# A change to a kernel

A Trainium2 kernel in raw Bass. Each change is traced through the code before it is run; then its result is given, and at the end why.

## The inputs

From the reference program:

~~~python
D_MODEL = 1024
BATCH = 1
SEQ = 1024
DEPTH = 1
RET_HEADS = 4
RET_DK = 128
RET_DV = 256
RET_CHUNK = 128
NSA_HEADS = 8
NSA_KV_GROUPS = 2
NSA_GROUP_HEADS = NSA_HEADS // NSA_KV_GROUPS
NSA_DK = 64
CMP_BLOCK = 32
CMP_STRIDE = 16
CMP_HIDDEN = 256
SEL_BLOCK = 64
SEL_TOPK = 8
WINDOW = 512
D_FF = 2816
CONV_W = 3
EPS = 1e-6
NEG = -1e30
FORCE = 1e9
IN_SIZES = (RET_HEADS * RET_DK, RET_HEADS * RET_DK, RET_HEADS * RET_DV, RET_HEADS * RET_DV,
            NSA_HEADS * NSA_DK,
            NSA_KV_GROUPS * NSA_DK, NSA_KV_GROUPS * NSA_DK, NSA_KV_GROUPS * NSA_DK,
            NSA_KV_GROUPS * NSA_DK, NSA_KV_GROUPS * NSA_DK, NSA_KV_GROUPS * NSA_DK,
            3 * NSA_HEADS, D_MODEL, D_MODEL)
N_IN = sum(IN_SIZES)
_first_inputs = first_inputs
_narrow_inputs = first_inputs
D_MIX = D_MODEL
D_RWKV = D_MIX // 2
D_S5 = D_MIX - D_RWKV
RWKV_HEAD = 64
N_RWKV_HEADS = D_RWKV // RWKV_HEAD
LORA_W = 64
LORA_A = 64
LORA_G = 128
S5_CH = 16
S5_STATE = 64
def setup_inputs(seed=0):
    out = dict(first_inputs(seed))
    for name, value in second_inputs(seed + 1).items():
        if name != "x":
            out[name + "_2"] = value
    return out
def setup_inputs(seed=0):
    import zlib
    import numpy as np
    out = dict(_drawn_inputs(seed))
    spreads = {}
    factors = {'cmp_b1_v': 3.581,
     'b_ada_2': 8.0,
     'rw_w2_2': 8.0,
     'rw_a0_2': 8.0,
     'rw_a2_2': 4.957,
     'rw_k_k_2': 23.07,
     'rw_k_a_2': 7.902,
     'rw_lnx_w_2': 32.166,
     'rw_lnx_b_2': 200.0,
     's5_a_re_2': 64.0,
     's5_a_im_2': 64.0,
     's5_log_dt_2': 64.0,
     's5_b_re_2': 64.0,
     's5_b_im_2': 64.0,
     's5_c_re_2': 64.0,
     's5_c_im_2': 64.0,
     's5_b_glu_2': 28.746,
     's5_gain_2': 24.631}
    for name, (base, spread) in spreads.items():
        noise = np.random.default_rng([zlib.crc32(name.encode()), seed]).standard_normal(out[name].shape)
        drawn = base * np.exp(spread * noise) if base else spread * noise
        out[name] = __import__('jax').numpy.asarray(drawn.astype(out[name].dtype))
    for name, factor in factors.items():
        out[name] = (out[name] * factor).astype(out[name].dtype)
    return out
~~~

## The kernel

This version passes the check below. Parts that the changes do not touch are left out, as marked.

~~~python
from contextlib import ExitStack, contextmanager
import numpy as np
import concourse.bass as bass
from concourse import mybir
P = 128
F32 = mybir.dt.float32
F32R = mybir.dt.float32r
ACT = mybir.ActivationFunctionType
ALU = mybir.AluOpType
AX = mybir.AxisListType.X
S = 1024
D = 1024
KD = D // P
NT = S // P
HALF = 512
NH = S // HALF
# ... lines 17 to 19 left out
KCR, VCR, KS, VS, KW, VW, GA, GB, GATE = 28, 29, 30, 31, 32, 33, 34, 42, 50
N_PROJ = 51
GATE_COL = 4352
N_GATE = 24
RET_H, RET_DK, RET_DV = 4, 128, 256
NSA_H, NSA_G, NSA_D = 8, 2, 64
NC_PAD, N_CMP = 64, 63
CMP_LEN, CMP_STRIDE, CMP_HID = 32, 16, 256
N_BLK, SEL_K = 16, 8
N_KROWS = N_BLK + 2
WINDOW = 512
# ... lines 31 to 33 left out
ZR, ZK, ZV, ZLO, ZG, UU = 0, 4, 8, 12, 13, 14
# ... lines 35 to 44 left out
        self.retired, self.kept = [], {}
    def at(self, name, kib, shape, dtype=F32):
        return self.nc.alloc_sbuf_tensor_at(name, shape, dtype, offset=ARENA + int(kib * KB))
SEMAPHORES = 157
@contextmanager
def phase(nc, mem, names, banks=(), keep=(), drop=()):
# ... lines 51 to 62 left out
        mem.retired = [sem for n, sem in sems.items() if n not in keep] + [mem.kept.pop(n) for n in drop]
# ... lines 64 to 76 left out
def both(names):
    return " ".join(f"{n}{b}" for n in names.split() for b in range(2)) + " "
# ... lines 79 to 94 left out
def gemm(nc, mem, name, n_units, k_tiles, weight, rhs, epilogue, extra="", norm=None, first=None, then=None, after=None, keep=(), drop=()):
    order = (1, 0) if first == 1 else (0, 1)
    raw, w_hi, w_lo = ([x[b] for b in order] for x in mem.weights)
# ... lines 98 to 100 left out
    hi, lo = rhs
# ... lines 102 to 106 left out
    with phase(nc, mem, names, banks, keep, drop) as (block, s, ps):
        acc = [ps["acc0"], ps["acc1"]]
# ... lines 109 to 111 left out
        def _(sp):
            for u in range(ready_units, last_unit):
                b = u % 2
                if u >= 2 and nth(u) > 1:
                    sp.wait_ge(s[f"split_done{b}"], nth(u) - 1)
                tiles, view = (KD, then) if u == n_units else (k_tiles, weight(u))
                sp.dma_start(raw[b][:, 0:tiles, :], view).then_inc(s[f"weight_loaded{b}"], 16)
# ... lines 119 to 135 left out
        def _(pe):
            for u in range(n_units):
                b = u % 2
                if u >= ready_units:
                    pe.wait_ge(s[f"split_done{b}"], nth(u))
                if u >= 2:
                    pe.wait_ge(s[f"acc_read{b}"], u // 2)
                ready = (lambda k: norm.ready(pe, k)) if norm and u == 0 else None
                three_pass(nc, acc[b], w_hi[b], w_lo[b], hi, lo, k_tiles, ready=ready).then_inc(s[f"products_done{b}"], 1)
        epilogue(block, s, acc, ps)
def pool_high(nc, out, x, one):
    return nc.gpsimd.tensor_tensor(out, x, one.unsqueeze(2).broadcast_to(x.shape), ALU.mult)
def three_pass(nc, acc, w_hi, w_lo, hi, lo, k_tiles, w_cols=slice(0, P), ready=None):
    last = None
    for k in range(k_tiles):
        if ready:
            ready(k)
        last = tile_products(nc, acc, w_hi, w_lo, hi, lo, k, k_tiles, w_cols)
    return last
def tile_products(nc, acc, w_hi, w_lo, hi, lo, k, k_tiles, w_cols=slice(0, P), halves=NH):
# ... lines 156 to 180 left out
class FirstTiles:
    def __init__(self, nc, mem, env, ins, gain):
        self.nc, self.env, self.ins = nc, env, ins
# ... lines 184 to 186 left out
        self.square = [mem.at(f"x_square{i}", 176 + 4 * i, [P, D]) for i in range(2)]
# ... lines 188 to 201 left out
    def act_part(self, act, s, halves):
        nc, env, stats = self.nc, self.env, self.stats
        def square(i):
            act.wait_ge(s[f"x_in{i}"], 16)
            if i >= 2:
                act.wait_ge(s["inverted"], i - 1)
            nc.scalar.activation(self.square[i % 2][:], self.xin[i][:], ACT.Square, accum_out=stats[:, 0, i:i + 1]).then_inc(s["squared"], 1)
# ... lines 209 to 215 left out
        def high(i):
            act.wait_ge(s["mid_done"], 2 * i + 2)
            nc.scalar.activation(env["hi"][:, :, i * P:(i + 1) * P], self.mid[i % 2][:], ACT.Copy).then_inc(s["hi_done"], 1)
# ... lines 219 to 228 left out
    def dve_part(self, dve, s, normed, rows_ps):
        nc, env, stats = self.nc, self.env, self.stats
# ... lines 231 to 253 left out
        def low(i):
            c = slice(i * P, (i + 1) * P)
            dve.wait_ge(s["hi_done"], i + 1)
            nc.vector.tensor_tensor(env["lo"][:, :, c], self.mid[i % 2][:], env["hi"][:, :, c], ALU.subtract).then_inc(s["lo_done"], 1)
# ... lines 258 to 302 left out
def rms_programs(nc, mem, env, block, s, tot, name, at, tails, act_middle=None, ready_sums=None):
    xT, ones, ident = env["xT"], env["ones"], env["ident"]
    sq = [mem.at(f"{name}_sq{b}", at + 4 * b, [P, S]) for b in range(2)]
    sums = ready_sums or mem.at(f"{name}_sums", at + 8, [P, S])
# ... lines 307 to 331 left out
                nc.vector.tensor_copy(sums[:], sq[0][:]).then_inc(s["summed"], 1)
            else:
                dve.wait_ge(s["summed"], k)
                nc.vector.tensor_tensor(sums[:], sums[:], sq[k % 2][:], ALU.add).then_inc(s["summed"], 1)
# ... lines 336 to 357 left out
class SplitNorm:
    pool_unit = 1
    def __init__(self, nc, mem, env, name, gain=None, scale=None, shift=None, sums=None):
        self.nc, self.mem, self.env, self.name, self.gain, self.scale, self.shift = nc, mem, env, name, gain, scale, shift
        self.sums = sums
    def programs(self, block, s, tot, at, act_middle=None):
        nc, prm, xT, gain, scale, shift = self.nc, self.env["prm"], self.env["xT"], self.gain, self.scale, self.shift
        hi = self.env["hi"]
        self.s = s
        def tails(rstd, mid):
# ... lines 368 to 376 left out
            def dve_tail(dve):
                for k in range(KD):
# ... lines 379 to 382 left out
                    if gain is None:
                        nc.vector.tensor_tensor(mid[k % 2][:], xT[:, k, :], rstd, ALU.mult).then_inc(s["mid_done"], 1)
# ... lines 385 to 389 left out
    def first_low(self, dve):
        nc, hi, lo = self.nc, self.env["hi"], self.env["lo"]
        dve.wait_ge(self.s["hi_done"], 1)
        nc.vector.tensor_tensor(lo[:, 0, :], self.mid[0][:], hi[:, 0, :], ALU.subtract).then_inc(self.s["first_low"], 1)
        dve.wait_ge(self.s["first_low"], 1)
    def pool_part(self, pool):
        nc, hi, lo = self.nc, self.env["hi"], self.env["lo"]
        for k in range(1, KD):
            pool.wait_ge(self.s["hi_done"], k + 1)
            nc.gpsimd.tensor_tensor(lo[:, k, :], self.mid[k % 2][:], hi[:, k, :], ALU.subtract).then_inc(self.s["lo_done"], 1)
    def ready(self, pe, k):
# ... lines 401 to 404 left out
class TwoNorms(SplitNorm):
    SEMS = "total root_done diag_done rstd_done norm_step hi_done lo_done first_low mid_done modulated "
    def programs(self, block, s, tot, other, at):
        nc, prm, xT, hi = self.nc, self.env["prm"], self.env["xT"], self.env["hi"]
# ... lines 409 to 414 left out
        first, second = compact[:, 0:NT], compact[:, NT:2 * NT]
        self.s = s
        @block.tensor
        def _(pe):
            for j, sums in enumerate(self.sums):
                for i in range(NT):
                    last = nc.tensor.matmul(tot[:, 0, j * NT + i:j * NT + i + 1], sums[:, i * P:(i + 1) * P], ones[:, 0:1], start=True, stop=True)
            last.then_inc(s["total"], 1)
            for j, (first_tile, out) in enumerate(((NT, tot), (0, other))):
                for h in range(NH):
                    tile = first_tile + h * NT // 2
                    pe.wait_ge(s["diag_done"], (j * NH + h + 1) * NT // 2)
                    last = nc.tensor.matmul(out[:, h, :], ones[:], diag[:, tile:tile + NT // 2, :], start=True, stop=True)
                last.then_inc(s["rstd_done"], 1)
        @block.scalar
        def _(act):
            act.wait_ge(s["norm_step"], 3)
            nc.scalar.activation(compact[:], compact[:], ACT.Sqrt, scale=float(D)).then_inc(s["root_done"], 1)
            act.wait_ge(s["root_done"], 1)
            for i in [*range(NT, 2 * NT), *range(NT)]:
                nc.scalar.activation(diag[:, i, :], ident[:], ACT.Copy, scale=compact[:, i:i + 1]).then_inc(s["diag_done"], 1)
            act.wait_ge(s["ada_ready"], 2)
            for k in range(KD):
                act.wait_ge(s["mid_done"], k + 1)
                nc.scalar.activation(mid[k % 2][:], mid[k % 2][:], ACT.Identity, bias=prm[:, shift + k:shift + k + 1],
                                     scale=prm[:, scale + k:scale + k + 1]).then_inc(s["modulated"], 1)
                act.wait_ge(s["modulated"], k + 1)
                nc.scalar.activation(hi[:, k, :], mid[k % 2][:], ACT.Copy).then_inc(s["hi_done"], 1)
# ... lines 443 to 465 left out
def norm_out(nc, mem, env, name, gain, out, sums):
    xT, prm, ident, ones = env["xT"], env["prm"], env["ident"], env["ones"]
# ... lines 468 to 473 left out
    with phase(nc, mem, "gains_ready total norm_step root_done stored turned0 turned1 turned2 read0 read1 read2 ", banks) as (block, s, ps):
        tot = ps["tot"]
        @block.tensor
        def _(pe):
            for i in range(NT):
                last = nc.tensor.matmul(tot[:, i:i + 1], sums[:, i * P:(i + 1) * P], ones[:, 0:1], start=True, stop=True)
            last.then_inc(s["total"], 1)
            pe.wait_ge(s["gains_ready"], KD)
            for i in range(NT):
                b = i % TURNS
                if i >= TURNS:
                    pe.wait_ge(s[f"read{b}"], i // TURNS)
                for k in range(KD):
                    last = nc.tensor.matmul(ps[f"turn{b}"][:, k, :], xT[:, k, i * P:(i + 1) * P], diag[k][:], start=True, stop=True)
                last.then_inc(s[f"turned{b}"], 1)
        @block.vector
        def _(dve):
            for k in range(KD):
                nc.vector.tensor_scalar(diag[k][:], ident[:], prm[:, gain + k:gain + k + 1], None, ALU.mult).then_inc(s["gains_ready"], 1)
            steps = Steps(dve, s["norm_step"])
            dve.wait_ge(s["total"], 1)
            steps.link(nc.vector.tensor_scalar(compact[:], tot[:, 0:NT], 1.0 / D, EPS, ALU.mult, ALU.add))
            steps.do(nc.vector.reciprocal(compact[:], compact[:]))
            dve.wait_ge(s["root_done"], 1)
            for i in range(1, NT, 2):
                b = i % TURNS
                dve.wait_ge(s[f"turned{b}"], i // TURNS + 1)
                nc.vector.tensor_scalar(rows[i][:].rearrange("p (k f) -> p k f", k=KD), ps[f"turn{b}"][:], compact[:, i:i + 1], None,
                                        ALU.mult).then_inc(s[f"read{b}"], 1)
        @block.scalar
        def _(act):
            act.wait_ge(s["norm_step"], 2)
            nc.scalar.activation(compact[:], compact[:], ACT.Sqrt).then_inc(s["root_done"], 1)
            act.wait_ge(s["root_done"], 1)
            for i in range(0, NT, 2):
                b = i % TURNS
                act.wait_ge(s[f"turned{b}"], i // TURNS + 1)
                nc.scalar.activation(rows[i][:].rearrange("p (k f) -> p k f", k=KD), ps[f"turn{b}"][:], ACT.Copy,
                                     scale=compact[:, i:i + 1]).then_inc(s[f"read{b}"], 1)
        @block.sync
        def _(sp):
            for i in range(NT):
                sp.wait_ge(s[f"read{i % TURNS}"], i // TURNS + 1)
                sp.dma_start(o[i], rows[i][:]).then_inc(s["stored"], 16)
            sp.wait_ge(s["stored"], 16 * NT)
def residual_gemm(nc, mem, env, name, weight, rhs, k_tiles, first, sums, xsave, gate=None, norm=None):
    xT, prm = env["xT"], env["prm"]
    sq = mem.at(f"{name}_sq", 202.5, [P, S])
    def epilogue(block, s, acc, ps):
        @block.scalar
        def _(act):
            for u in range(KD):
                act.wait_ge(s[f"acc_read{u % 2}"], u // 2 + 1)
                if u < KD - 1:
                    act.dma_start(xsave[:, u, :], xT[:, u, :]).then_inc(s["x_kept"], 16)
                if u > 0:
                    act.wait_ge(s["sum_done"], u)
                nc.scalar.activation(sq[:], xT[:, u, :], ACT.Square).then_inc(s["square_done"], 1)
            act.wait_ge(s["x_kept"], 16 * (KD - 1))
        @block.vector
        def _(dve):
            def add(u):
                b, p = u % 2, u // 2
                dve.wait_ge(s[f"products_done{b}"], p + 1)
                if norm:
                    dve.wait_ge(s[f"x_back{u // 4}"], 16)
                x = xT[:, u, :].rearrange("p (h t) -> p h t", h=NH)
                if gate is None:
                    nc.vector.tensor_tensor(x, x, acc[b][:], ALU.add).then_inc(s[f"acc_read{b}"], 1)
                else:
                    nc.vector.scalar_tensor_tensor(out=x, in0=acc[b][:], scalar=prm[:, gate + u:gate + u + 1], in1=x,
                                                   op0=ALU.mult, op1=ALU.add).then_inc(s[f"acc_read{b}"], 1)
            def add_square(u):
                dve.wait_ge(s["square_done"], u + 1)
                if u == 0:
                    nc.vector.tensor_copy(sums[:], sq[:]).then_inc(s["sum_done"], 1)
                else:
                    dve.wait_ge(s["sum_done"], u)
                    nc.vector.tensor_tensor(sums[:], sums[:], sq[:], ALU.add).then_inc(s["sum_done"], 1)
            for u in range(KD):
                add(u)
                add_square(u)
    gemm(nc, mem, name, KD, k_tiles, weight, rhs, epilogue, extra="square_done sum_done x_kept ", first=first,
         norm=norm)
# ... lines 558 to 563 stand in the diff
HF = FT // 2
W_RING, G_RING, ROW_SEMS, EDGE = 8, 8, 8, 3
B11, T1_UP, B21, B22, T3_UP, T2_UP, T4_UP = range(7)
P1_, P2_, P6_, P5_, P7_, P3_, P4_ = range(7)
G_PIECE = (B11, B21, T2_UP, T1_UP, T3_UP, B22, T4_UP)
BANK_SET = (0, 1, 0, 1, 0, 1, 0)
REOPENED = (False, False, True, False, True, True, True)
TARGET = ((0, 0), (0, 0), (0, 1), (4, 1), (4, 1), (0, 1), (4, 0))
COMPLETES = (False, True, False, False, True, True, True)
N_STEP = 7 * HF
X_BACK = {10: (0, 0), 30: (0, 1), 40: (4, 1), 50: (4, 0)}
# ... lines 575 to 579 left out
def feed_forward(nc, mem, env, name, up, down, kind, norm, sums, spill, xsave, gate=None, w_ada=None):
    xT, prm, ident, ones = env["xT"], env["prm"], env["ident"], env["ones"]
    gain, scale, shift = norm
    in_sums = sums[0][1]
    h = xT
    b_hi = mem.at(f"{name}_bhi", 40, [P, PAIR_SLOTS, 4, HALF], F32R)
    b_lo = mem.at(f"{name}_blo", 96, [P, PAIR_SLOTS, 4, HALF], F32R)
    raw = [[mem.at(f"{name}_raw{q}{i}", 152 + 8 * q + 4 * i, [P, KD, P]) for i in range(2)] for q in range(2)]
# ... lines 588 to 596 left out
    if w_ada is not None:
# ... lines 598 to 605 left out
    w_hi = [mem.at(f"{name}_whi{i}", a, [P, HALF], F32R) for i, a in enumerate(w_ring)]
    w_lo = [mem.at(f"{name}_wlo{i}", a + 2, [P, HALF], F32R) for i, a in enumerate(w_ring)]
# ... lines 608 to 612 left out
    sq = [[mem.at(f"{name}_sq{i}{b}", 194 + 4 * i + 2 * b, [P, HALF]) for b in range(2)] for i in range(len(sums))]
# ... lines 614 to 620 left out
    ada_chunks = {3 + 3 * c // 2: c for c in range(6 * D // ADA_W)} if w_ada is not None else {}
    names = ("raw_in0 raw_in1 x_saved total norm_step root_done diag_low diag_high rstd_done mid_done modulated b_high b_low_v b_low_p "
# ... lines 623 to 625 left out
             "vector_step conv_done activated g_made gt_step gt_made g_stored0 g_stored1 t_stored "
             "w_high w_low g_high g_low s_step s_made uses_done bank_done down_read x_back00 x_back01 x_back10 x_back11 "
             "square_done sum_done ")
# ... lines 629 to 631 left out
    with phase(nc, mem, names, [(f"bk{i}", [P, NH, HALF], F32) for i in range(4)]) as (block, s, ps):
# ... lines 633 to 638 left out
        halves = lambda k: slice(A11_B11, A22_T4 + 1, 5) if k < 4 else slice(A12_B21, S4_B22 + 1, 3)
# ... lines 640 to 644 left out
        def _(sp):
            def load_pair(p):
# ... lines 647 to 655 left out
                for n in range(2):
                    sp.dma_start(raw[q][n][:], up(n, tile_of(p))).then_inc(s[f"raw_in{q}"], 16)
# ... lines 658 to 712 left out
            sp.dma_start(xsave[:, KD - 1, :], xT[:, KD - 1, :]).then_inc(s["x_saved"], 16)
# ... lines 714 to 725 left out
            for i in range(8, N_STEP):
# ... lines 727 to 731 left out
                if i in X_BACK:
                    k, t = X_BACK[i]
                    c = slice(t * HALF, (t + 1) * HALF)
                    sp.dma_start(xT[:, k:k + 4, c], xsave[:, k:k + 4, c]).then_inc(s[f"x_back{k // 4}{t}"], 16)
        @block.gpsimd
        def _(pool):
            def low(slot, source, count):
                pool.wait_ge(s[f"high{slot}"], count)
                nc.gpsimd.tensor_tensor(a_lo[:, slot], source, a_hi[:, slot], ALU.subtract).then_inc(s[f"low{slot}"], 1)
# ... lines 741 to 744 left out
            for k in range(1, KD, 2):
                pool.wait_ge(s["b_high"], k + 1)
                nc.gpsimd.tensor_tensor(b_lo[:, halves(k), k % 4, :], h[:, k, :].rearrange("p (h t) -> p h t", h=NH),
                                        b_hi[:, halves(k), k % 4, :], ALU.subtract).then_inc(s["b_low_p"], 1)
# ... lines 749 to 894 left out
        def _(act):
            def high(slot, source, count):
                nc.scalar.activation(a_hi[:, slot], source, ACT.Copy).then_inc(s[f"high{slot}"], 1)
# ... lines 898 to 1068 left out
            steps = Steps(dve, s["vector_step"])
# ... lines 1070 to 1269 left out
                        nc.vector.tensor_copy(total, sq[i][0][:]).then_inc(s["sum_done"], 1)
# ... lines 1271 to 1341 left out
def projections_and_retention(nc, mem, env, w_in, projT, Y, s5d, N_, selT, ocmp, then, ins):
    prm, ident, hi, lo = env["prm"], env["ident"], env["hi"], env["lo"]
    N = len(PROJ_UNITS)
# ... lines 1345 to 1349 left out
    at = 104
    raw, w_hi, w_lo = mem.weights
    stage = [mem.at(f"proj_stage{b}", at + 24 + 4 * b, [P, NH, HALF]) for b in range(2)]
# ... lines 1353 to 1404 left out
    before = mem.at("cmp_before", 196, [P, N_BLK, N_BLK])
# ... lines 1406 to 1424 left out
    with phase(nc, mem, names, banks, keep=("unit_stored0", "unit_stored1")) as (block, s, ps):
        acc = [ps["acc0"], ps["acc1"]]
# ... lines 1427 to 1938 left out
        def _(dve):
            steps = Steps(dve, s["vector_step"])
# ... lines 1941 to 1956 left out
            def gated(m):
# ... lines 1958 to 1968 left out
            def state(m):
                h, n = divmod(m, NCH)
                st = stats[m % 2]
# ... lines 1972 to 1983 left out
            def normed(m):
                q, st = m % 2, stats[m % 2]
# ... lines 1986 to 2167 left out
                nc.vector.tensor_copy(N_["gates"][:], gate_ps).then_inc(s["gates_copied"], 1)
# ... lines 2169 to 2195 left out
            def tile_rank(g):
                other = imp[:, 1, g].unsqueeze(1).broadcast_to([P, N_BLK, N_BLK])
# ... lines 2198 to 2208 left out
            def tile_output(i):
# ... lines 2210 to 2212 left out
                gates = N_["gates"][:, i, 0:NSA_H].unsqueeze(2).broadcast_to([P, NSA_H, NSA_D])
# ... lines 2214 to 2285 left out
class SplitTiles:
    pool_unit = 1
    def __init__(self, nc, x, hi, lo):
        self.nc, self.x, self.hi, self.lo = nc, x, hi, lo
    def programs(self, block, s, tot, at):
        nc, x, hi, lo = self.nc, self.x, self.hi, self.lo
        self.s = s
        @block.scalar
        def _(act):
            for k in range(KD):
                nc.scalar.activation(hi[:, k, :], x(k), ACT.Copy).then_inc(s["hi_done"], 1)
        @block.vector
        def _(dve):
            for k in range(KD):
                dve.wait_ge(s["hi_done"], k + 1)
                nc.vector.tensor_tensor(lo[:, k, :], x(k), hi[:, k, :], ALU.subtract).then_inc(s["lo_done"], 1)
    def pool_part(self, pool):
        pass
    def ready(self, pe, k):
        pe.wait_ge(self.s["lo_done"], k + 1)
def load_queries(nc, sp, qh, projT, selT, ins, h, sem):
    sp.dma_start(qh[0:NSA_D], projT[h * NSA_D + NQ * P:(h + 1) * NSA_D + NQ * P, :]).then_inc(sem, 16)
    sp.dma_start(qh[NSA_D:NSA_D + N_BLK], selT[h // 4 * N_BLK:(h // 4 + 1) * N_BLK, :]).then_inc(sem, 16)
    sp.dma_start(qh[NSA_D + N_BLK:NSA_D + N_KROWS], ins["k_alibi"][h]).then_inc(sem, 16)
def split_queries(nc, steps, one, qh, q_high, q_low):
    low, blk = slice(0, NSA_D), slice(NSA_D, NSA_D + N_KROWS)
# ... lines 2312 to 2315 left out
class SplitTilesAndKeys(SplitTiles):
# ... lines 2317 to 2320 left out
        self.N, self.projT, self.selT, self.ins = N, projT, selT, ins
        self.one = mem.one
        self.raw = [mem.at(f"nsa_kraw{j}", 168 + 8 * j, [P, NSA_G, S]) for j in range(2)]
    def programs(self, block, s, tot, at):
        super().programs(block, s, tot, at)
        nc, N, raw, projT, ins = self.nc, self.N, self.raw, self.projT, self.ins
        rows = NSA_D + N_KROWS
        low = slice(0, NSA_D)
        @block.gpsimd
        def _(pool):
            for j, t in enumerate((KS, KW)):
                k = projT[t * P:(t + 1) * P, :].rearrange("(g d) t -> d g t", d=NSA_D)
                pool.dma_start(raw[j][low], k).then_inc(s["keys_in"], 16)
                pool.dma_start(raw[j][NSA_D:rows], ins[("k_krows", "k_wrows")[j]]).then_inc(s["keys_in"], 16)
            load_queries(nc, pool, N["qh"], projT, self.selT, ins, 0, s["query_in"])
            pool.dma_start(N["edges"][:], ins["k_edges"]).then_inc(s["edges_in"], 16)
            pool.dma_start(N["eye"][:], ins["k_ident"]).then_inc(s["edges_in"], 16)
        @block.scalar
        def _(act):
            act.wait_ge(s["lo_done"], KD)
            for j, (both_parts, blk) in enumerate(((N["ks_both"], N["ks_blk"]), (N["kw_both"], N["kw_blk"]))):
                act.wait_ge(s["keys_in"], 64)
                nc.scalar.activation(both_parts[low], raw[j][low], ACT.Copy).then_inc(s["keys_high"], 1)
                nc.scalar.activation(blk[0:rows], raw[j][0:rows], ACT.Copy).then_inc(s["keys_rest"], 1)
        @block.vector
        def _(dve):
            for j, both_parts in enumerate((N["ks_both"], N["kw_both"])):
                dve.wait_ge(s["keys_high"], j + 1)
                nc.vector.tensor_tensor(both_parts[NSA_D:P], raw[j][low], both_parts[low], ALU.subtract).then_inc(s["keys_rest"], 1)
    def pool_part(self, pool):
        N, s = self.N, self.s
# ... lines 2352 to 2354 left out
        split_queries(self.nc, steps, self.one, N["qh"], N["q_high"][0][0], N["q_low"][0][0]).then_inc(s["query_split"], 1)
        load_queries(self.nc, pool, N["q_raw"][0][1], self.projT, self.selT, self.ins, 1, s["second_in"])
    def second_queries(self, pool):
        N, s = self.N, self.s
# ... lines 2359 to 2361 left out
        split_queries(self.nc, steps, self.one, N["q_raw"][0][1], N["q_high"][0][1], N["q_low"][0][1]).then_inc(s["second_split"], 1)
        pool.wait_ge(s["second_split"], 1)
        pool.wait_ge(s["edges_in"], 32)
def nsa_buffers(mem):
    return dict(
# ... lines 2367 to 2372 left out
        gates=mem.at("nsa_gates", 205.5625, [P, NT, N_GATE]),
# ... lines 2374 to 2381 left out
def nsa_attend(nc, mem, env, N, projT, selT, ocmp, then, ins):
    ident, hi, lo = env["ident"], env["hi"], env["lo"]
# ... lines 2384 to 2387 left out
    raw, w_hi, w_lo = (x[0][:, 0:4, :] for x in mem.weights)
    NP = NSA_H // 2
    names = both("scores_done max_done exp_done inverted scaled grouped group_copied o_done o_read q_in q_split")
    names += "o_in0 o_in1 o_in2 o_in3 o_in4 o_in5 o_in6 o_in7 vector_step pool_step weight_loaded weight_high weight_split"
# ... lines 2392 to 2394 left out
    first = lambda i, r: 0 if r == 0 else max(0, i - WINDOW // P)
    tiles = lambda i, r: i + 1 - first(i, r)
    GROUPS, before = [], []
    for j, (p, b, i, r) in enumerate(JOBS):
        before.append(len(GROUPS))
        for g in range(-(-tiles(i, r) // 4)):
            GROUPS.append((j, 4 * g, min(4, tiles(i, r) - 4 * g)))
    NG = len(GROUPS)
    before.append(NG)
    left = [f"{n}_stored{b}" for n in ("unit", "ya") for b in range(2)]
    with phase(nc, mem, names, banks, drop=left) as (block, s, ps):
        def groups_of(j, parity=None):
            return [n for n in range(before[j], before[j + 1]) if parity is None or n % 2 == parity]
# ... lines 2408 to 2416 stand in the diff
                        sp.wait_ge(s[f"q_split{b}"], p - 1)
                        sp.wait_ge(s[f"scores_done{b}"], PER_PAIR // 2 * (p - 1))
                    load_queries(nc, sp, q_raw[p % 2][b], projT, selT, ins, 2 * p + b, s[f"q_in{b}"])
# ... lines 2420 to 2425 stand in the diff
            def split(p, b):
                pool.wait_ge(s[f"q_in{b}"], 48 * p)
                if p > 1:
                    pool.wait_ge(s[f"scores_done{b}"], PER_PAIR // 2 * (p - 1))
                split_queries(nc, steps, mem.one, q_raw[p % 2][b], q_high[p % 2][b], q_low[p % 2][b]).then_inc(s[f"q_split{b}"], 1)
            pool.wait_ge(s["weight_loaded"], 16)
            pool_high(nc, w_hi, raw, mem.one).then_inc(s["weight_high"], 1)
            pool.wait_ge(s["weight_high"], 1)
            nc.gpsimd.tensor_tensor(w_lo, raw, w_hi, ALU.subtract).then_inc(s["weight_split"], 1)
            for p in range(1, NP):
                for b in range(2):
                    split(p, b)
        @block.tensor
        def _(pe):
            def scores(j):
# ... lines 2441 to 2444 left out
                n, f, rows = tiles(i, r) * P, first(i, r) * P, NSA_D + N_KROWS
                both_parts, high = (N["ks_both"], N["ks_blk"]) if r == 0 else (N["kw_both"], N["kw_blk"])
                q = slice(i * P, (i + 1) * P)
                for c in range(0, n, HALF):
# ... lines 2449 to 2451 left out
                    nc.tensor.matmul(out, q_low[p % 2][b][0:rows, q], high[0:rows, p // 2, k], start=True, stop=False, skip_group_check=True)
# ... lines 2453 to 2466 left out
            def values(m):
# ... lines 2468 to 2480 left out
                for t in range(tiles(i, r)):
                    end = t == tiles(i, r) - 1
                    for b in range(2):
                        last = nc.tensor.matmul(out[b], v[:, first(i, r) + t, cols], probT[(2 * m + b) % 4][:, t, :],
# ... lines 2485 to 2505 left out
        def _(act):
# ... lines 2507 to 2516 left out
            for j in range(NJ + 1):
                if j == 1:
                    for b in range(2):
                        act.wait_ge(mem.kept[f"ya_stored{b}"], 16 * (KD // 2))
# ... lines 2521 to 2526 left out
        def _(dve):
# ... lines 2528 to 2532 left out
            steps = Steps(dve, s["vector_step"])
            def weight(j):
                p, b, i, r = JOBS[j]
                dve.wait_ge(s[f"exp_done{b}"], j // 2 + 1)
                dve.wait_ge(s[f"scaled{b}"], j // 2)
                nc.vector.reciprocal(small[b][:, 2:3], small[b][:, 1:2]).then_inc(s[f"inverted{b}"], 1)
                gate = (1 + r) * NSA_H + 2 * p + b
                n = tiles(i, r) * P
                dve.wait_ge(s[f"inverted{b}"], j // 2 + 1)
                nc.vector.tensor_scalar(prob[j % 4][:, 0:n], prob[j % 4][:, 0:n], small[b][:, 2:3], N["gates"][:, i, gate:gate + 1],
                                        ALU.mult, ALU.mult).then_inc(s[f"scaled{b}"], 1)
            def output(m):
# ... lines 2545 to 2549 left out
                c = slice(i * P, (i + 1) * P)
                out = ps[f"ob{i % 2}"][:, 0:P]
                steps.link(nc.vector.tensor_copy(hi[:, p, c], out))
                nc.vector.tensor_tensor(lo[:, p, c], out, hi[:, p, c], ALU.subtract).then_inc(s[f"o_read{i % 2}"], 1)
            maxima(0)
            maxima(1)
            for j in range(NJ):
                weight(j)
                if j + 2 < NJ:
                    maxima(j + 2)
                if j > 3 and j % 2 == 0:
# ... lines 2561 to 2571 stand in the diff
        def _(act):
            def body(p, b):
                u = 2 * p + b
                act.wait_ge(s[f"acc_read{b}"], p)
# ... lines 2576 to 2611 stand in the diff
RWKV_TILES = 4
RWKV_LEVELS = 5
DECAY = float(np.exp(-0.5))
LAST_SCAN = (2, 4, 6, 7, 9, 10, 13)
RWKV_BANKS = [f"{n}{b}" for n in "XWPQ" for b in range(2)]
def rwkv_buffers(mem):
    return dict(
        lora=mem.at("rw_lora", 202.5, [P, S]),
        glo=mem.at("rw_glo", 36, [P, S]),
        wa2=mem.at("rw_wa2", 197, [P, HALF]),
# ... lines 2622 to 2634 left out
def rwkv_bank_uses():
    at, count = {}, {b: 0 for b in RWKV_BANKS}
    def use(banks, *key):
        for b in banks.split():
# ... lines 2639 to 2709 left out
def rwkv(nc, mem, env, zT, rw, ins, then, channel):
    prm, ident, hi, lo, xT = env["prm"], env["ident"], env["hi"], env["lo"], env["xT"]
    T, NL = RWKV_TILES, RWKV_LEVELS
    at = rwkv_bank_uses()
# ... lines 2714 to 2716 left out
    sq = mem.at("rw_sq", 28, [P, S])
# ... lines 2718 to 2739 left out
    halves = [slice(t * HALF, (t + 1) * HALF) for t in range(NH)]
    raw, w_hi, w_lo = (x[0] for x in mem.weights)
# ... lines 2742 to 2748 left out
    def unit_stored(eng):
        eng.wait_ge(mem.kept["unit_stored1"], 16 * (N_UNITS // 2))
    with phase(nc, mem, names, banks, drop=left) as (block, s, ps):
# ... lines 2752 to 2760 left out
        def _(sp):
# ... lines 2762 to 2764 left out
            for f in range(T):
# ... lines 2766 to 2768 left out
                if f == 1:
                    unit_stored(sp)
                    sp.wait_ge(mem.kept["rs_stored"], 16)
# ... lines 2772 to 2778 left out
            sp.dma_start(raw[:], then).then_inc(s["weight_loaded"], 16)
# ... lines 2780 to 2783 left out
        def _(pe):
            def half_products(name, f, w, x):
                for t in range(NH):
                    free(pe, f"W{t}", name, f)
                    nc.tensor.matmul(W[:, t, :], w, x[:, halves[t]], start=True, stop=True).then_inc(s[f"written_W{t}"], 1)
# ... lines 2789 to 2982 left out
            def gates(f):
# ... lines 2984 to 3155 left out
            def high(f):
                for t in range(NH):
                    taken(act, f"W{t}", "gate", f)
                nc.scalar.activation(tile_of(hi, f), Y[f % 2][:], ACT.Copy).then_inc(s["high"], 1)
# ... lines 3160 to 3264 left out
                nc.gpsimd.tensor_tensor(tile_of(lo, f), Y[f % 2][:], tile_of(hi, f), ALU.subtract).then_inc(s["low"], 1)
# ... lines 3266 to 3282 left out
            nc.gpsimd.tensor_tensor(w_lo[:], raw[:], w_hi[:], ALU.subtract).then_inc(s["weight_split"], 1)
# ... lines 3284 to 3286 left out
            st = Steps(dve, s["vector_step"])
# ... lines 3288 to 3492 left out
def projections2_and_s5(nc, mem, env, w_in2, proj2T, uperm, yperm, xsave, gated, gate_rs, s5d, sums, rw, ins):
    prm, hi, lo, xT = env["prm"], env["hi"], env["lo"], env["xT"]
    units = list(range(UU, N_PROJ2)) + [ZLO, ZG] + list(range(ZLO))
    opened = {ZLO: rw["lora"], ZG: rw["glo"]}
    N, NU, NG = N_PROJ2 + 4, N_PROJ2 - UU, 4
# ... lines 3498 to 3500 left out
    tiles_of = lambda u: NG if is_gate(u) else KD
# ... lines 3502 to 3507 left out
    sq = mem.at("glu_sq", 16, [P, S])
# ... lines 3509 to 3512 left out
    raw = [mem.at(f"proj2_raw{b}", 104 + 4 * b, [P, KD, P]) for b in range(2)]
    w_hi = [mem.at(f"proj2_whi{b}", 112 + 4 * b, [P, KD, P], F32R) for b in range(2)]
    w_lo = [mem.at(f"proj2_wlo{b}", 120 + 4 * b, [P, KD, P], F32R) for b in range(2)]
    stage = [mem.at(f"proj2_stage{b}", 128 + 4 * b, [P, S]) for b in range(2)]
# ... lines 3517 to 3539 left out
    with phase(nc, mem, names, banks, keep=("unit_stored1", "rs_stored")) as (block, s, ps):
        acc = [ps["acc0"], ps["acc1"]]
# ... lines 3542 to 3545 left out
        def unit_stored(eng, u):
# ... lines 3547 to 3583 left out
        def _(pool):
            def split(u):
# ... lines 3586 to 3602 left out
        def _(pe):
# ... lines 3604 to 3656 left out
            for u in range(2, N):
# ... lines 3658 to 3662 left out
                x_hi, x_lo = (z_hi, z_lo) if is_gate(u) else (hi, lo)
# ... lines 3664 to 3679 left out
        def _(act):
            rows = yperm.rearrange("(g o c) j m -> o j c g m", o=2, c=S5_C)
            def store(u):
# ... lines 3683 to 3712 left out
            def gate(u):
# ... lines 3714 to 3757 left out
        def _(dve):
            steps = Steps(dve, s["vector_step"])
# ... lines 3760 to 3810 left out
            def read_gate(u):
                b, p, g = u % 2, u // 2, u - GLU_SLOT
                dve.wait_ge(s[f"acc_half{b}"], p + 1)
                tt(zz[:, g, :], zz[:, g, :], gout[b][:], ALU.mult).then_inc(s[f"acc_read{b}"], 1)
                dve.wait_ge(s[f"acc_read{b}"], p + 1)
# ... lines 3816 to 3818 left out
                else:
                    steps.link(tt(sq[:], zz[:, g, :], zz[:, g, :], ALU.mult))
                    tt(gsums[:], gsums[:], sq[:], ALU.add).then_inc(s["gate_summed"], 1)
                    dve.wait_ge(s["gate_summed"], g + 1)
            def low_part(h):
                dve.wait_ge(s["z_high"], h + 1)
                tt(z_lo[:, h, :], zz[:, h, :], z_hi[:, h, :], ALU.subtract).then_inc(s["z_split"], 1)
# ... lines 3826 to 3843 left out
class GatedTiles:
# ... lines 3845 to 3847 left out
        self.nc, self.env, self.gated, self.gate_rs, self.xsave = nc, env, gated, gate_rs, xsave
        self.zz = mem.at("mix2_gated", 136, [P, 4, S])
        self.rs = mem.at("mix2_rs", 152, [P, S])
    def load(self, sp, sem):
        sp.dma_start(self.zz[:], self.gated).then_inc(sem, 16)
        sp.dma_start(self.rs[:], self.gate_rs).then_inc(sem, 16)
    def programs(self, block, s, tot, at):
        nc, prm, hi, lo, zz, rs, xT = self.nc, self.env["prm"], self.env["hi"], self.env["lo"], self.zz, self.rs, self.env["xT"]
        self.s = s
        @block.scalar
        def _(act):
            for i in range(2):
                act.dma_start(xT[:, 4 * i:4 * i + 4, :], self.xsave[:, 4 * i:4 * i + 4, :]).then_inc(s[f"x_back{i}"], 16)
            for k in range(4):
                act.wait_ge(s["gated_scaled"], k + 1)
                nc.scalar.activation(hi[:, 4 + k, :], zz[:, k, :], ACT.Copy).then_inc(s["hi_done"], 1)
        @block.vector
        def _(dve):
            for k in range(4):
                c = PRM["s5_gain_2"] + k
                nc.vector.scalar_tensor_tensor(out=zz[:, k, :], in0=zz[:, k, :], scalar=prm[:, c:c + 1], in1=rs[:],
                                               op0=ALU.mult, op1=ALU.mult).then_inc(s["gated_scaled"], 1)
                dve.wait_ge(s["hi_done"], k + 1)
                nc.vector.tensor_tensor(lo[:, 4 + k, :], zz[:, k, :], hi[:, 4 + k, :], ALU.subtract).then_inc(s["lo_done"], 1)
    def pool_part(self, pool):
        pass
    def ready(self, pe, k):
# ... lines 3875 to 3934 left out
def build(nc, ins, out):
    mem = Memory(nc)
    env = dict(
        xT=mem.at("xT", 0, [P, KD, S]),
# ... lines 3939 to 3941 left out
        hi=mem.at("h_hi", 40, [P, KD, S], F32R),
        lo=mem.at("h_lo", 72, [P, KD, S], F32R),
    )
    mem.one = env["ones"][:, 0:1]
    mem.weights = [[mem.at(f"{n}{b}", at + 4 * b, [P, KD, P], F32 if n == "raw" else F32R) for b in range(2)]
                   for n, at in (("raw", 104), ("whi", 112), ("wlo", 120))]
    h = (env["hi"], env["lo"])
    scratch = lambda name, shape: nc.dram_tensor(name, shape, F32, kind="Internal").ap()
    projT = scratch("projT", [N_PROJ * P, S])
    proj2T = scratch("proj2T", [N_PROJ2 * P, S])
    yaT = scratch("yaT", [D, S])
# ... lines 3953 to 3957 left out
    xmid = scratch("xmid", [P, KD, S])
    spill = scratch("ffn_gated", [HF, 7, P, HALF])
    gated = scratch("gated", [P, 4, S])
    gate_rs = scratch("gate_rs", [P, S])
    s5d = dict(vin=scratch("s5_vin", [P, GP, 2, P]), wc=scratch("s5_wc", [P, 2, GP, STEP + 1, S5_C]),
               tab=scratch("s5_tab", [P, 3, GP, NCK]), kall=scratch("s5_kall", [S5_C, S5_G, STEP, S5_C]))
    w_in = ins["w_in"].rearrange("a (k p) n -> (a p) k n", p=P)
    Y = [mem.at(f"ret_Y{h}", 136 + 8 * h, [P, 2, S]) for h in range(RET_H)]
    N = nsa_buffers(mem)
    projections_and_retention(nc, mem, env, w_in, projT, Y, s5d, N, selT, ocmp, columns(ins["w_ret_o"], KD)(0), ins)
    keys = SplitTilesAndKeys(nc, mem, lambda k: Y[k // 2][:, k % 2, :], env["hi"], env["lo"], N, projT, selT, ins)
    gemm(nc, mem, "ret_out", KD, KD, columns(ins["w_ret_o"], KD), h,
         gated_epilogue(nc, mem, "ret_out", projT[GA * P:(GA + KD) * P, :], store=yaT), norm=keys, first=1,
# ... lines 3971 to 3980 stand in the diff
                 (PRM["norm_ffn"], None, None), [(None, sums), (PRM["norm_final"], sums_g)], spill, xmid,
                 w_ada=ins["w_ada_2"].rearrange("a (k p) n -> (a p) k n", p=P))
    w_in2 = ins["w_in_2"].rearrange("a (k p) n -> (a p) k n", p=P)
    rw = rwkv_buffers(mem)
    projections2_and_s5(nc, mem, env, w_in2, proj2T, uperm, yperm, xsave, gated, gate_rs, s5d, (sums, sums_g), rw, ins)
    channel = GatedTiles(nc, mem, env, gated, gate_rs, xsave)
    rwkv(nc, mem, env, proj2T, rw, ins, columns(ins["w_out_2"], KD)(0), channel)
    residual_gemm(nc, mem, env, "mix2_out", columns(ins["w_out_2"], KD), h, KD, 0, sums, xmid, gate=ADA + 16, norm=channel)
    up2 = [ins[n].rearrange("a (k p) n -> (a p) k n", p=P) for n in ("ffn_w_gate_2", "ffn_w_up_2")]
    feed_forward(nc, mem, env, "ffn2", lambda i, f: up2[i][:, :, f * P:f * P + P], rows(ins["ffn_w_down_2"]), "silu",
                 (None, ADA + 32, ADA + 24), [(None, sums)], spill, xmid, gate=ADA + 40)
    norm_out(nc, mem, env, "final", PRM["final_gain_2"], out, sums)
# ... lines 3993 to 4006 left out
~~~

## The check

Each version is built for the chip and then run in the instruction-level simulator with its race detector on. The run must end, and the outputs must be finite and agree with the reference within bounds. A version can fail by a data race, a semaphore race, a deadlock, NaN or inf, wrong values, a read of memory that it has not written, or a refusal by the build. The simulator fills memory that was never written with NaN and refuses most reads of bytes that still belong to an earlier tile.

## Change 1, to the kernel above

~~~diff
--- before.py
+++ after.py
@@ -558,6 +558,127 @@
 def columns(w, k_tiles):
     v = w.rearrange("a (k p) n -> (a p) k n", p=P)
     return lambda u: v[:, :, bass.ds(u * P, P)]
+def attention_and_mixer_out(nc, mem, env, projT, yaT, w_nsa, w_out, merged, sums, xmid):
+    xT, hi, lo = env["xT"], env["hi"], env["lo"]
+    m_hi, m_lo = merged
+    raw, w_hi, w_lo = mem.weights
+    gates = [mem.at(f"outs_gate{i}", a, [P, S]) for i, a in enumerate((192, 196, 88, 92))]
+    other = [mem.at(f"outs_other{b}", 56 + 4 * b, [P, S]) for b in range(2)]
+    stage = [mem.at(f"outs_stage{b}", 64 + 4 * b, [P, S]) for b in range(2)]
+    sq = mem.at("outs_sq", 202.5, [P, S])
+    NG, K_NSA = len(gates), 4
+    N = 2 * KD
+    tiles_of = lambda u: K_NSA if u < KD else KD
+    weight = lambda u: w_nsa(u) if u < KD else w_out(u - KD)
+    halves = lambda x: x.rearrange("p (h t) -> p h t", h=NH)
+    names = both("weight_loaded weight_high weight_split products_done acc_read other_in")
+    names += "gate_in0 gate_in1 gate_in2 gate_in3 gate_on summed high low square_done sum_done x_kept "
+    with phase(nc, mem, names, [(f"acc{b}", [P, NH, HALF], F32) for b in range(2)]) as (block, s, ps):
+        acc = [ps["acc0"], ps["acc1"]]
+        def loads_of(u):
+            return u // 2 + u % 2
+        @block.sync
+        def _(sp):
+            def load_gate(u):
+                if u >= NG:
+                    sp.wait_ge(s[f"acc_read{u % 2}"], (u - NG) // 2 + 1)
+                sp.dma_start(gates[u % NG][:], projT[(GB + u) * P:(GB + u + 1) * P, :]).then_inc(s[f"gate_in{u % NG}"], 16)
+            def load_other(u):
+                if u >= 2:
+                    sp.wait_ge(s["summed"], u - 1)
+                sp.dma_start(other[u % 2][:], yaT[u * P:(u + 1) * P, :]).then_inc(s[f"other_in{u % 2}"], 16)
+            load_gate(0)
+            load_other(0)
+            for u in range(1, N):
+                b = u % 2
+                if u >= 3:
+                    sp.wait_ge(s[f"weight_split{b}"], loads_of(u) - 1)
+                sp.dma_start(raw[b][:, 0:tiles_of(u), :], weight(u)).then_inc(s[f"weight_loaded{b}"], 16)
+                if u < KD:
+                    load_gate(u)
+                    load_other(u)
+        @block.gpsimd
+        def _(pool):
+            for u in range(1, N):
+                b, n = u % 2, tiles_of(u)
+                pool.wait_ge(s[f"weight_loaded{b}"], 16 * loads_of(u))
+                if u >= 2:
+                    pool.wait_ge(s[f"products_done{b}"], u // 2)
+                pool_high(nc, w_hi[b][:, 0:n, :], raw[b][:, 0:n, :], mem.one).then_inc(s[f"weight_high{b}"], 1)
+                pool.wait_ge(s[f"weight_high{b}"], loads_of(u))
+                nc.gpsimd.tensor_tensor(w_lo[b][:, 0:n, :], raw[b][:, 0:n, :], w_hi[b][:, 0:n, :],
+                                        ALU.subtract).then_inc(s[f"weight_split{b}"], 1)
+        @block.tensor
+        def _(pe):
+            for u in range(N):
+                b, n = u % 2, tiles_of(u)
+                if u >= 1:
+                    pe.wait_ge(s[f"weight_split{b}"], loads_of(u))
+                if u >= 2:
+                    pe.wait_ge(s[f"acc_read{b}"], u // 2)
+                x_hi, x_lo = (hi, lo) if u < KD else merged
+                ready = (lambda k: pe.wait_ge(s["low"], k + 1)) if u == KD else None
+                three_pass(nc, acc[b], w_hi[b], w_lo[b], x_hi, x_lo, n, ready=ready).then_inc(s[f"products_done{b}"], 1)
+        @block.scalar
+        def _(act):
+            def open_gate(u):
+                act.wait_ge(s[f"gate_in{u % NG}"], 16 * (u // NG + 1))
+                nc.scalar.activation(gates[u % NG][:], gates[u % NG][:], ACT.Sigmoid).then_inc(s["gate_on"], 1)
+            def high(u):
+                act.wait_ge(s["summed"], u + 1)
+                nc.scalar.activation(m_hi[:, u, :], stage[u % 2][:], ACT.Copy).then_inc(s["high"], 1)
+            def square(u):
+                act.wait_ge(s[f"acc_read{u % 2}"], KD // 2 + u // 2 + 1)
+                if u < KD - 1:
+                    act.dma_start(xmid[:, u, :], xT[:, u, :]).then_inc(s["x_kept"], 16)
+                if u > 0:
+                    act.wait_ge(s["sum_done"], u)
+                nc.scalar.activation(sq[:], xT[:, u, :], ACT.Square).then_inc(s["square_done"], 1)
+            open_gate(0)
+            open_gate(1)
+            for u in range(KD):
+                high(u)
+                if u + 2 < KD:
+                    open_gate(u + 2)
+            for u in range(KD):
+                square(u)
+            act.wait_ge(s["x_kept"], 16 * (KD - 1))
+        @block.vector
+        def _(dve):
+            tt = nc.vector.tensor_tensor
+            def merge(u):
+                b = u % 2
+                dve.wait_ge(s[f"products_done{b}"], u // 2 + 1)
+                dve.wait_ge(s["gate_on"], u + 1)
+                if u >= 2:
+                    dve.wait_ge(s["low"], u - 1)
+                tt(halves(stage[b][:]), acc[b][:], halves(gates[u % NG][:]), ALU.mult).then_inc(s[f"acc_read{b}"], 1)
+                dve.wait_ge(s[f"acc_read{b}"], u // 2 + 1)
+                dve.wait_ge(s[f"other_in{b}"], 16 * (u // 2 + 1))
+                tt(stage[b][:], stage[b][:], other[b][:], ALU.add).then_inc(s["summed"], 1)
+            def low_part(u):
+                dve.wait_ge(s["high"], u + 1)
+                tt(m_lo[:, u, :], stage[u % 2][:], m_hi[:, u, :], ALU.subtract).then_inc(s["low"], 1)
+            def add(u):
+                b = u % 2
+                dve.wait_ge(s[f"products_done{b}"], KD // 2 + u // 2 + 1)
+                x = halves(xT[:, u, :])
+                tt(x, x, acc[b][:], ALU.add).then_inc(s[f"acc_read{b}"], 1)
+            def add_square(u):
+                dve.wait_ge(s["square_done"], u + 1)
+                if u == 0:
+                    nc.vector.tensor_copy(sums[:], sq[:]).then_inc(s["sum_done"], 1)
+                else:
+                    dve.wait_ge(s["sum_done"], u)
+                    tt(sums[:], sums[:], sq[:], ALU.add).then_inc(s["sum_done"], 1)
+            for u in range(KD):
+                merge(u)
+                if u > 0:
+                    low_part(u - 1)
+            low_part(KD - 1)
+            for u in range(KD):
+                add(u)
+                add_square(u)
 ADA_W = 4 * P
 PAIR_SLOTS = 7
 A11_B11, S1_T1, S2_T2, A12_B21, S3_T3, A22_T4, S4_B22 = range(PAIR_SLOTS)
@@ -2408,9 +2529,6 @@
         @block.sync
         def _(sp):
             sp.dma_start(raw, then).then_inc(s["weight_loaded"], 16)
-            for b in range(2):
-                sp.wait_ge(mem.kept[f"unit_stored{b}"], 16 * ((N_PROJ + 1 - b) // 2))
-                sp.wait_ge(mem.kept[f"ya_stored{b}"], 16 * (KD // 2))
             for p in range(1, NP):
                 for b in range(2):
                     if p > 1:
@@ -2420,6 +2538,9 @@
                 if p == 1:
                     for i in range(NT):
                         sp.dma_start(N["o"][:, i, :], ocmp[:, i, :]).then_inc(s[f"o_in{i}"], 16)
+            for b in range(2):
+                sp.wait_ge(mem.kept[f"unit_stored{b}"], 16 * ((N_PROJ + 1 - b) // 2))
+                sp.wait_ge(mem.kept[f"ya_stored{b}"], 16 * (KD // 2))
         @block.gpsimd
         def _(pool):
             steps = Steps(pool, s["pool_step"])
@@ -2561,11 +2682,9 @@
                     output((j - 4) // 2)
             output(NJ // 2 - 2)
             output(NJ // 2 - 1)
-def gated_epilogue(nc, mem, name, gate, store=None, other=None, split=None):
+def gated_epilogue(nc, mem, name, gate, store):
     gbuf = [mem.at(f"{name}_gate{b}", 192 + 4 * b, [P, S]) for b in range(2)]
-    if store is None:
-        mbuf = mem.at(f"{name}_other", 200, [P, S])
-    st = [mem.at(f"{name}_stage{b}", (128 if store is not None else 92) + 4 * b, [P, S]) for b in range(2)]
+    st = [mem.at(f"{name}_stage{b}", 128 + 4 * b, [P, S]) for b in range(2)]
     halves = lambda x: x.rearrange("p (h t) -> p h t", h=NH)
     def epilogue(block, s, acc, ps):
         @block.scalar
@@ -2576,36 +2695,16 @@
                 act.dma_start(gbuf[b][:], gate[bass.ds(u * P, P), :]).then_inc(s[f"loaded{b}"], 16)
                 act.wait_ge(s[f"loaded{b}"], 16 * p + 16)
                 nc.scalar.activation(gbuf[b][:], gbuf[b][:], ACT.Sigmoid).then_inc(s[f"epilogue_a{b}"], 1)
-                if store is not None:
-                    act.wait_ge(s[f"acc_read{b}"], p + 1)
-                    act.dma_start(store[bass.ds(u * P, P), :], st[b][:]).then_inc(s[f"ya_stored{b}"], 16)
-                else:
-                    act.wait_ge(s["merged"], u)
-                    act.dma_start(mbuf[:], other[bass.ds(u * P, P), :]).then_inc(s[f"stored{b}"], 16)
+                act.wait_ge(s[f"acc_read{b}"], p + 1)
+                act.dma_start(store[bass.ds(u * P, P), :], st[b][:]).then_inc(s[f"ya_stored{b}"], 16)
             pairs(act, KD, body)
-            if store is None:
-                for b in range(2):
-                    act.wait_ge(s[f"stored{b}"], 16 * (KD // 2))
         @block.vector
         def _(dve):
             def body(p, b):
-                u = 2 * p + b
                 dve.wait_ge(s[f"products_done{b}"], p + 1)
-                if store is not None:
-                    dve.wait_ge(s[f"ya_stored{b}"], 16 * p)
+                dve.wait_ge(s[f"ya_stored{b}"], 16 * p)
                 dve.wait_ge(s[f"epilogue_a{b}"], p + 1)
                 nc.vector.tensor_tensor(halves(st[b][:]), acc[b][:], halves(gbuf[b][:]), ALU.mult).then_inc(s[f"acc_read{b}"], 1)
-                if store is None:
-                    m_hi, m_lo = split
-                    tile = lambda x: x[:, bass.ds(u, 1), :].rearrange("p k t -> p (k t)")
-                    dve.wait_ge(s[f"acc_read{b}"], p + 1)
-                    dve.wait_ge(s[f"stored{b}"], 16 * p + 16)
-                    nc.vector.tensor_tensor(st[b][:], st[b][:], mbuf[:], ALU.add).then_inc(s["merged"], 1)
-                    dve.wait_ge(s["merged"], u + 1)
-                    nc.vector.tensor_scalar(tile(m_hi), st[b][:], 1.0, None, ALU.mult).then_inc(s[f"epilogue_b{b}"], 1)
-                    dve.wait_ge(s[f"epilogue_b{b}"], p + 1)
-                    nc.vector.tensor_tensor(tile(m_lo), st[b][:], tile(m_hi), ALU.subtract).then_inc(s["vector_step"], 1)
-                    dve.wait_ge(s["vector_step"], u + 1)
             pairs(dve, KD, body)
     return epilogue
 L = 64
@@ -3971,10 +4070,8 @@
          extra="ya_stored0 ya_stored1 loaded0 loaded1 epilogue_a0 epilogue_a1 ", after=keys.second_queries, keep=("ya_stored0", "ya_stored1"))
     nsa_attend(nc, mem, env, N, projT, selT, ocmp, columns(ins["w_nsa_o"], 4)(0), ins)
     merged = (mem.at("merged_hi", 128, [P, KD, S], F32R), mem.at("merged_lo", 160, [P, KD, S], F32R))
-    gemm(nc, mem, "nsa_out", KD, 4, columns(ins["w_nsa_o"], 4), h,
-         gated_epilogue(nc, mem, "nsa_out", projT[GB * P:(GB + KD) * P, :], other=yaT, split=merged), extra="stored0 stored1 loaded0 loaded1 epilogue_a0 epilogue_a1 epilogue_b0 epilogue_b1 vector_step merged ", first=0, then=columns(ins["w_out"], KD)(0))
     sums, sums_g = (mem.at(f"square_sums{i}", (36, 202.5)[i], [P, S]) for i in range(2))
-    residual_gemm(nc, mem, env, "mix_out", columns(ins["w_out"], KD), merged, KD, 0, sums, xmid)
+    attention_and_mixer_out(nc, mem, env, projT, yaT, columns(ins["w_nsa_o"], 4), columns(ins["w_out"], KD), merged, sums, xmid)
     up = ins["w_up"].rearrange("a (k p) n -> (a p) k n", p=P)
     rows = lambda w: (lambda f: w.rearrange("a (f p) n -> f (a p) n", p=P)[f])
     feed_forward(nc, mem, env, "ffn", lambda i, f: up[:, :, f * P + i * FT * P:f * P + i * FT * P + P], rows(ins["w_down"]), "conv",
~~~

### Trace

**Step 1. Hunks in order.**
(a) New `attention_and_mixer_out`: gates at 192, 196, 88, 92 KiB, `outs_other` 56/60, `outs_stage` 64/68, `outs_sq` 202.5. It has banks `acc0`/`acc1` and 23 semaphores.
(b) and (c) In `nsa_attend`, the sync waits on kept `unit_stored{b}` and `ya_stored{b}` move from before the query loads to the queue's end.
(d) and (e) `gated_epilogue` keeps only its store branch.
(f) `build` replaces the `nsa_out` gemm and the `mix_out` `residual_gemm` with the new call.

**Step 2. Space and aliasing.** The attention output uses four tiles: `hi[:, 0:4]` is 40..56 and `lo[:, 0:4]` is 72..88. `other` is 56..64, `stage` 64..72, and gates 2 and 3 are 88..96. All of these lie in halves that `K_NSA = 4` never reads. Weights are 104..128, merged 128..192, gates 0 and 1 192..200, `sq` 202.5..206.5. `sums` is 36..40 and `xT` is 0..32. No two live buffers meet. `sq` has the offset of the removed `mix_out_sq`, so the top does not grow.

**Step 3. Who writes unit 0's weights?** `nsa_attend` takes `x[0][:, 0:4, :]` and its pool writes `w_hi` and `w_lo` there. PE unit 0 uses `w_hi[0]`, `w_lo[0]` with n = 4, and only `if u >= 1` waits for a split. The bytes exist under that name from the previous phase. The removed `then=` prefetch served `mix_out`; unit 8 is now loaded in the loop from `w_out(0)`.

**Step 4. Weight ring counts.** `loads_of` gives 1, 1, 2, 2, 3, 3 for u = 1..6, and 8 for u = 15. Odd parity loads 1, 3, 5 count 1, 2, 3; even parity loads 2, 4, 6 count 1, 2, 3.
SP at u = 3 needs `weight_split1` >= 1, so raw[1] has been read by both pool operations. At u = 8 it needs `weight_split0` >= 3, which is unit 6.
Pool at u = 2 needs `products_done0` >= 1 (unit 0), and at u = 8 needs 4 (unit 6). At u = 15 it needs `products_done1` >= 7 (unit 13). `w_lo` reads `w_hi` only after `weight_high{b}` reaches `loads_of(u)`. Each load is issued after its predecessor was consumed, so two loads never share a semaphore in flight.

**Step 5. Accumulators.** PE at u = 2 waits `acc_read0` >= 1 (merge 0), at u = 8 >= 4 (merge 6), at u = 10 >= 5 (add 0), at u = 15 `acc_read1` >= 7 (add 5). `merge(u)` waits `products_done{b}` >= u//2+1; `add(u)` waits 4+u//2+1, so add 0 needs 5, which is unit 8. Writer and reader of one bank set are ordered, as the collision rule in the Trainium skill's PSUM page requires.

**Step 6. Can gate slots be overwritten early?** `load_gate(4)` waits `acc_read0` >= 1, the multiply that read slot 0. Load 5 waits `acc_read1` >= 1, load 6 `acc_read0` >= 2, load 7 `acc_read1` >= 2; each is the read of the slot being replaced. `open_gate(4)` waits `gate_in0` >= 32. `gate_on` rises in ACT order, and merge u waits u+1. The slots are safe.

**Step 7. Other and stage.** `load_other(2)` waits `summed` >= 1, the end of merge 0's add. Merge 2 rewrites stage[0] after `low` >= 1; low 0 itself waited for high 0, so both stage readers are finished. The add within merge waits `acc_read{b}` >= u//2+1, which closes the same-engine read after write. High 7 waits `summed` >= 8, and low 7 waits `high` >= 8.

**Step 8. Is there a cycle?** DVE issues merge0, merge1, low0, merge2, low1 and so on. Merge 2 needs low 1 count (already issued), gate_on 3 (ACT issues it after high 0), product 2, and other 2. SP reaches other 2 after `summed` >= 1. At u = 3 SP waits split1 >= 1 and then `summed` >= 2; merge 1 needs only weight 1, gate 1 and other 1, all issued. At u = 4 it waits split0 >= 1, acc_read0 >= 1, `summed` >= 3; merge 2's inputs were issued at u = 2.
At u = 7 it waits `summed` >= 6, with merge 5 fed at u = 5. Beyond that, load 8 waits unit 6's split, and no step waits on a later load of its own queue. No cycle appears.

**Step 9. Unit 8 and the merged operand.** `ready` waits `low` >= k+1 per k; low k follows high k, so m_hi and m_lo tile k are both written. After k = 7 all eight are present for units 9..15. DVE finishes low 7 before add 0, so PE unit 8 is not blocked by it.

**Step 10. Residual tail.** `square(0)` waits `acc_read0` >= 5, i.e. add 0. `add_square(0)` waits `square_done` >= 1, and `square(1)` waits `sum_done` >= 1 before rewriting `sq`. Seven x copies give `x_kept` 112, matching `16 * (KD - 1)`. Square 7 waits `acc_read1` >= 8. The tail agrees with the body it replaces.

**Step 11. Operands.** Pool operations touch SBUF only. Each DVE instruction has at most one PSUM input. All new operands start at partition 0. `raw[b][:, 0:4, :]` matches `w_nsa(u)`.

**Step 12. Epilogue cleanup.** The sole remaining caller passes `store=yaT`. ACT keeps its `u`; DVE no longer uses it. `ya_stored{b}` >= 16p still protects `st`.

**Step 13. What did the moved waits protect?** First, DRAM: `load_queries` for heads 2..7 reads `projT` rows of NQ, now without `unit_stored` ahead of it on SP. The preceding `ret_out` phase reads `projT` for keys, heads 0 and 1, and GA gates, with no unit wait on its printed lines. Its `st` at 128..136 also overwrites `proj_stage` (104+24 = 128..136) without a printed one. Stage reuse may already order all but the last stores, but the unit order and store waits are left out, so this is not fully closable. GB and `yaT` are read only in the next phase, after the waits at SP's end.

**Step 14. SBUF under the moved waits.** `yaT` stores still read 128..136 as `nsa_attend` starts. ACT still waits `ya_stored` at `j == 1`. SP now writes `q_raw[1]` and `N["o"]` before its own wait; their addresses are left out. `q_raw[0][1]` was already filled during `ret_out` beside live stages, so that one is clear of `st`. The rest stays open.

**Step 15. Dropped semaphores.** `left` is popped after the phase; SP reaches the full counts, 16*26, 16*25 and 16*4, before it ends. Retirement remains behind completion.

**Step 16. Weighing.** The new phase closes in counts, space and order. The riskiest new access is the early `load_queries` read and `q_raw[1]`/`N["o"]` write; the residual hazard is a race if a late unit holds queries or a buffer meets 128..136. The printed lines show neither, and ACT's `ya_stored` wait covers its own writes. The riskiest access inside the new phase, the gate reload, is closed by `sp.wait_ge(s[f"acc_read{u % 2}"], (u - NG) // 2 + 1)`. The forecast is a pass, with a race as the main alternative.

Verdict before the run: it passes the check (chance of passing: 76 in 100).

### Result

The version passed the check. It also gave the right result on a Trainium2 chip.

## Why change 1 passed

A near version deadlocked:

~~~text
DeadlockException: Deadlock detected!
simulate(): machine quiescent with 14 timeline(s) still parked — deadlock:
  The program has branches, so an instruction said to be still to come may never run.
  Core 0: SP is stuck at I-12702 (DMACopy, kernel.py:585): gated_12669 (Sem242) is 0 and must be >= 1. Nothing found on this core adds to it under that name.
  Core 0: DVE is stuck at I-13531 (EventSemaphore, just before kernel.py:655): gate_on_12668 (Sem241) is 4 and m
~~~

From that version to this one:

~~~diff
--- before.py
+++ after.py
@@ -573,5 +573,5 @@
     halves = lambda x: x.rearrange("p (h t) -> p h t", h=NH)
     names = both("weight_loaded weight_high weight_split products_done acc_read other_in")
-    names += "gate_in0 gate_in1 gate_in2 gate_in3 gate_on gated summed high low square_done sum_done x_kept "
+    names += "gate_in0 gate_in1 gate_in2 gate_in3 gate_on summed high low square_done sum_done x_kept "
     with phase(nc, mem, names, [(f"acc{b}", [P, NH, HALF], F32) for b in range(2)]) as (block, s, ps):
         acc = [ps["acc0"], ps["acc1"]]
@@ -582,5 +582,5 @@
             def load_gate(u):
                 if u >= NG:
-                    sp.wait_ge(s["gated"], u - NG + 1)
+                    sp.wait_ge(s[f"acc_read{u % 2}"], (u - NG) // 2 + 1)
                 sp.dma_start(gates[u % NG][:], projT[(GB + u) * P:(GB + u + 1) * P, :]).then_inc(s[f"gate_in{u % NG}"], 16)
             def load_other(u):
~~~

The place most exposed is the reload of the four gate slots. `load_gate(4)` overwrites slot 0, which `merge(0)` reads as `gates[u % NG]`. That reading instruction is `tt(halves(stage[b][:]), acc[b][:], halves(gates[u % NG][:]), ALU.mult)`, and its one increment is `.then_inc(s[f"acc_read{b}"], 1)`. This version waits on that same counter: `sp.wait_ge(s[f"acc_read{u % 2}"], (u - NG) // 2 + 1)`. For u = 4, 5, 6, 7 it asks for 1, 1, 2, 2 on parities 0, 1, 0, 1, which merges 0, 1, 2, 3 supply. None of them needs a gate loaded later, so the wait orders the overwrite and can be met.

The near version waited on `gated`. The two hunks between the versions change only the name list and this wait, so no instruction there increments `gated`. The message says so: SP is stuck with `gated` at 0, needing 1, which is u = 4 (4 - 4 + 1), and nothing adds to it. Gates 0 to 3 were loaded and opened, hence `gate_on` at 4 with DVE parked; the message is cut off, but `merge(4)` waiting for 5 follows from `act.wait_ge(s[f"gate_in{u % NG}"], ...)` before the opening. The deciding rule, that a wait needs an increment that reaches its value, comes from the code and the message.

The trace in hindsight. The forecast was right. Step 6 decided it: it ties each reload to the multiply that read the slot, and step 8 shows that no wait depends on a later load. Recounted, the values 1, 1, 2, 2, the 32 on `gate_in0`, the store totals 26, 25 and 4 times 16, and `x_kept` at 112 all hold. Steps 13 and 14 rested on left-out lines: the unit order, the store waits and the addresses of `q_raw[1]` and `N["o"]`. The simulator pass shows no race found there in the checked program; the right result on the chip is a separate run and does not by itself prove the order. Step 16 ranked the moved waits as the main residual risk, while the near failure sat in the gate reload that it named as the riskiest access inside the new phase.

When a phase is rewritten with a ring of reloaded buffers, match every reload wait to a printed increment on the instruction that last reads the slot, or on one ordered behind it, and count that it reaches the awaited value without needing the reload itself.
